# A change to a kernel

A Trainium2 kernel in raw Bass. Each change is traced through the code before it is run; then its result is given, and at the end why.

## The inputs

From the reference program:

~~~python
D_MODEL = 1024
BATCH = 1
SEQ = 128
DEPTH = 2
DEC_BATCH = 1
DEC_SEQ = 512
PAST_LEN = 128
GRID_W = 64
POS_BASE = 10000.0
N_EVEN = (DEPTH + 1) // 2
N_ODD = DEPTH // 2
N_DIR = 2
A_HEADS = 12
A_HEAD_DIM = 64
D_A = A_HEADS * A_HEAD_DIM
DECAY_LORA = 64
AAA_LORA = 64
GATE_LORA = 128
B_GROUPS = 4
B_GROUP_DIM = 64
D_B = B_GROUPS * B_GROUP_DIM
D_C = 512
CONV_WIDTH = 31
D_HEADS = 4
D_HEAD_DIM = 128
D_D = D_HEADS * D_HEAD_DIM
CHUNK = 128
N_EXPERTS = 16
D_EXPERT = 1024
EC_FACTOR = 2
RMS_EPS = 1e-6
LN_EPS = 1e-5
GN_EPS = 64e-5
kernel_name = 'hybrid_rwkv7_fnet_conformer_gmlp_ec_moe_diffusion_step'
~~~

The reference program's inputs, by name, type and shape:

~~~text
x_prompt: float32 [1, 128, 1024]
x_sample: float32 [1, 512, 1024]
state_wkv: float32 [1, 1, 2, 12, 64, 64]
c: float32 [1, 1024]
c_ctx: float32 [1024]
mod_w: float32 [2, 1024, 6144]
mod_b: float32 [2, 6144]
norm_mix: float32 [2, 1024]
norm_ffn: float32 [2, 1024]
final_norm: float32 [1024]
ev_w_in: float32 [1, 1024, 2560]
ev_w_out: float32 [1, 1024, 1024]
ev_mu_rkv: float32 [1, 3, 768]
ev_mu_wag: float32 [1, 3, 1024]
ev_w0: float32 [1, 2, 768]
ev_w1: float32 [1, 2, 1024, 64]
ev_w2: float32 [1, 2, 64, 768]
ev_a0: float32 [1, 2, 768]
ev_a1: float32 [1, 2, 1024, 64]
ev_a2: float32 [1, 2, 64, 768]
ev_g1: float32 [1, 1024, 128]
ev_g2: float32 [1, 128, 768]
ev_k_k: float32 [1, 768]
ev_k_a: float32 [1, 768]
ev_r_k: float32 [1, 12, 64]
ev_gn_w: float32 [1, 768]
ev_gn_b: float32 [1, 768]
od_w_in: float32 [1, 1024, 2048]
od_w_out: float32 [1, 1024, 1024]
od_conv_w: float32 [1, 31, 512]
od_conv_b: float32 [1, 512]
od_cln_g: float32 [1, 512]
od_cln_b: float32 [1, 512]
od_vln_g: float32 [1, 512]
od_vln_b: float32 [1, 512]
od_w_s: float32 [1, 4, 128, 128]
od_b_s: float32 [1, 4, 128]
moe_router: float32 [2, 1024, 16]
moe_router_b: float32 [2, 16]
moe_w_gate: float32 [2, 16, 1024, 1024]
moe_w_up: float32 [2, 16, 1024, 1024]
moe_w_down: float32 [2, 16, 1024, 1024]
~~~

## The kernel

This version passes the check below. Parts that the changes do not touch are left out, as marked.

~~~python
from contextlib import ExitStack, contextmanager
import numpy as np
import concourse.bass as bass
from concourse import mybir
ALU = mybir.AluOpType
ACT = mybir.ActivationFunctionType
AX = mybir.AxisListType
F32 = mybir.dt.float32
F32R = mybir.dt.float32r
U8 = mybir.dt.uint8
U32 = mybir.dt.uint32
P = 128
D = 1024
KC = D // P
NS, NP = 512, 128
T = NS + NP
NT = T // P
ST = NS // P
SEGS = ((0, 0, NS), (1, NS, T))
HP = 6
HD = 64
E = 16
CAPS, CAPP = 2 * NS // E, 2 * NP // E
CAP = CAPS + CAPP
# ... lines 25 to 44 left out
def bcast(ap, axis, n):
    ap = ap.unsqueeze(axis)
    shape = list(ap.shape)
    shape[axis] = n
    return ap.broadcast_to(shape)
def build(nc, t):
    ctx = ExitStack()
    with ctx:
        def sb(name, shape, dt=F32):
            return ctx.enter_context(nc.sbuf_tensor(name, shape, dt))
        lasting, passing = {}, {}
        scope = []
        def sem(name):
            if name.startswith(("slab", "act_done", "dve_done", "pool_done", "sp_done", "pe_done", "swdma")):
                if name not in lasting:
                    lasting[name] = ctx.enter_context(nc.semaphore(name))
                return lasting[name]
            if name not in passing:
                passing[name] = scope[-1].enter_context(nc.semaphore(name))
            return passing[name]
# ... lines 65 to 76 left out
        mod = sb("mod", [P, 2, 6, KC, 2])
        gain = sb("gain", [P, 4, KC, 2])
# ... lines 79 to 82 left out
        tokstat = sb("tokstat", [P, 2, NT])
        route_bias = sb("route_bias", [P, NT, E])
        work = {}
        ps = ctx.enter_context(nc.psum_tensor("ps", [P, 8, 512], F32))
        psf = ps[:, :, :].rearrange("p b n -> p (b n)")
        def pair(q):
            return psf[:, q * 1024:q * 1024 + T]
# ... lines 90 to 141 left out
        def route_add(pe, i, w, src, seg, start=False, stop=False):
# ... lines 143 to 184 left out
        def keep_busy(pe, bank, n):
            for _ in range(n):
                pe.matmul(ps[:, bank, 0:P], ident, ident, start=True, stop=True)
# ... lines 188 to 193 left out
        class Carve:
            def __init__(self, at=0):
                self.at = at
                self.area, self.size = work["area"], work["size"]
            def __call__(self, *shape, parts=P):
                n = int(np.prod(shape))
                ap = self.area[0:parts, self.at:self.at + n]
                self.at += n
                assert self.at <= self.size, self.at
                if len(shape) == 1:
                    return ap
                names = "abcde"[:len(shape)]
                kw = {names[i]: shape[i] for i in range(1, len(shape))}
                return ap.rearrange(f"p ({' '.join(names)}) -> p {' '.join(names)}", **kw)
        ident = C("ident")
        for name in [f"slab{n}" for n in range(8)] + ["slab_free"] + ["act_done", "dve_done", "pool_done", "sp_done", "pe_done"]:
            sem(name)
        act_done, dve_done, pool_done, sp_done = (sem(e + "_done") for e in ("act", "dve", "pool", "sp"))
        @contextmanager
        def mixer_memory(layer):
            with ExitStack() as mem:
# ... lines 215 to 218 left out
                size = 32416
                area = mem.enter_context(nc.sbuf_tensor(f"wk_{layer}", [P, size], F32))
                work.update(area=area, size=size, mix=mix, lora=lora, tables=tables, m8=m8)
# ... lines 222 to 242 stand in the diff
            act.activation(tokstat[:, 0], token_sums(q), ACT.Sqrt, bias=eps[:, 0:1]).then_inc(sem("ms_root"), 1)
# ... lines 244 to 266 left out
        def norm(l, n, prefetch=None):
# ... lines 268 to 302 left out
        def first_weights():
            cv = Carve(PAIR0[0])
            return cv(KC, 3, P), cv(2, P)
        def load_pair0(sp):
            win, w2 = first_weights()
# ... lines 308 to 318 left out
            sp.wait_ge(sem("slab_free"), 1).then_inc(sem("slab_free"), -1)
# ... lines 320 to 331 left out
            last.then_inc(sem("slab_free"), 1)
            if final:
                pe.drain().then_inc(sem("rows_ready"), 1)
        def mod_turn(pe, parts, bank=6):
# ... lines 336 to 343 left out
        def take_mods(dve, a, b, bank=6):
# ... lines 345 to 381 left out
                    sp.sem_inc(sem("slab_free"), RING)
# ... lines 383 to 494 left out
                    def done(*names):
                        act.wait_ge(act_done, 1).then_inc(act_done, -1)
                        for name in names:
                            act.sem_inc(sem(name), 1)
# ... lines 499 to 528 left out
                    def done(n=1):
                        dve.wait_ge(dve_done, n).then_inc(dve_done, -n)
# ... lines 531 to 586 left out
        def even_heads():
# ... lines 588 to 594 left out
            win = ca(KC, 3, P)
# ... lines 596 to 604 left out
            vtok = ca(NT, P)
# ... lines 606 to 608 left out
            lw0 = ca(T)
# ... lines 610 to 614 left out
            stin = ca(2, HD)
# ... lines 616 to 625 stand in the diff
            tri = C("tri").rearrange("p (z n) -> p z n", z=2)
            lv = work["m8"]
# ... lines 628 to 642 left out
            with stage() as block:
# ... lines 644 to 663 left out
                    sp.wait_ge(sem("slab_free"), RING).then_inc(sem("slab_free"), -RING)
# ... lines 665 to 691 left out
                def _(pe):
                    HALF = ((0, HD), (HD, P))
# ... lines 694 to 952 left out
                def _(act):
                    def done(*names):
                        act.wait_ge(act_done, 1).then_inc(act_done, -1)
                        for name in names:
                            act.sem_inc(sem(name), 1)
                    def copy_raw(s, q, *names):
# ... lines 959 to 965 stand in the diff
# ... lines 966 to 1102 left out
                def _(pool):
                    pool.memset(s0, 0.0).then_inc(pool_done, 1)
                    pool.memset(gnv, 0.0).then_inc(pool_done, 1)
                    pool.wait_ge(pool_done, 2).then_inc(pool_done, -2)
# ... lines 1107 to 1113 stand in the diff
                            pool.tensor_copy(out[:, 0:NS + 1:NS], src[:, 1:NS + 2:NS]).then_inc(pool_done, 1)
                            pool.tensor_copy(out[:, NS - 1:T:NP], src[:, NS - 2:T - 1:NP]).then_inc(pool_done, 1)
# ... lines 1116 to 1126 left out
                def _(dve):
                    def done(n=1):
                        dve.wait_ge(dve_done, n).then_inc(dve_done, -n)
# ... lines 1130 to 1140 left out
                    def decay(z, lw=lw):
# ... lines 1142 to 1149 left out
                        dve.tensor_tensor(rel[:, z, :, 1:P + 1], rel[:, z, :, 1:P + 1], bcast(ctr, 2, P), ALU.subtract).then_inc(dve_done, 1)
                        dve.tensor_scalar(rel[:, z, :, 0], ctr, -1.0, None, ALU.mult).then_inc(dve_done, 1)
# ... lines 1152 to 1158 stand in the diff
                        dve.scalar_tensor_tensor(rkv[:, s], out, col("mu", s), src, ALU.mult, ALU.add).then_inc(dve_done, 1)
# ... lines 1160 to 1367 left out
        def out_proj(l):
            with stage() as block:
                @block.sync
# ... lines 1371 to 1376 stand in the diff
                        if m < 2:
                            last = out_chunk(pe, m, HP - 1, False, True)
                        else:
# ... lines 1380 to 1383 left out
                            if m == 4:
# ... lines 1385 to 1390 stand in the diff
                    sum_and_route_next(pe)
# ... lines 1392 to 1400 left out
                def _(dve):
                    fold_router(dve, l)
                    dve.wait_ge(sem("x_back"), 16).then_inc(sem("x_back"), -16)
                    for m in range(KC):
# ... lines 1405 to 1407 left out
                        for r, a, b in SEGS:
                            dve.scalar_tensor_tensor(x[:, m, a:b], pair(OUT_AT[m])[:, a:b], mod[:, l, 2, m, r:r + 1], x[:, m, a:b], ALU.mult, ALU.add).then_inc(dve_done, 1)
# ... lines 1410 to 1500 stand in the diff
                        dve.wait_ge(dve_done, n).then_inc(dve_done, -n)
# ... lines 1502 to 1512 left out
                    dve.tensor_reduce(mx, aff, AX.X, ALU.add).then_inc(dve_done, 1)
                    done()
# ... lines 1515 to 1556 stand in the diff
            XS = (xs0, xs1)
            GATE, UP, DOWN = range(3)
            MATRICES = ((GATE, 0), (UP, 0), (GATE, 1), (UP, 1), (DOWN, 0), (DOWN, 1))
            def bank_of(kind, ee):
                return 4 * ee + (0 if kind == GATE else 2)
            def across(b):
                return ps[:, b:b + 2].rearrange("p b (c s) -> p (b c) s", c=4)[:, :, 0:CAP]
            def spread(b):
                return psf[:, b * 512:b * 512 + NSP]
            def turned_hid(b):
# ... lines 1567 to 1577 stand in the diff
                            sp.wait_ge(sem("slab_free"), 1).then_inc(sem("slab_free"), -1)
                            load_raw(sp, l, i, n)
                        for n in range(RAW):
                            sp.wait_ge(sem("slab_free"), 1).then_inc(sem("slab_free"), -1)
                            load_raw(sp, l, i + 1, n)
# ... lines 1583 to 1589 stand in the diff
                @block.gpsimd
                def _(pool):
# ... lines 1592 to 1604 stand in the diff
                    pool.sem_inc(sem("ys0_free"), 1)
                    pool.sem_inc(sem("ys1_free"), 1)
                    for i in range(E // 2):
                        for ee in range(2):
# ... lines 1609 to 1614 stand in the diff
                            pool.indirect_dma_start(t["ysum"][:, :], bass.IndirectOffsetOnAxis(idx[:, e:e + 1], 0), ys[:, ee], None,
                                                    compute_op=ALU.add).then_inc(sem("swdma_y"), 16)
# ... lines 1617 to 1623 left out
                    pool.wait_ge(sem("ys1_free"), 1).then_inc(sem("ys1_free"), -1)
# ... lines 1625 to 1635 stand in the diff
                        return last
# ... lines 1637 to 1643 stand in the diff
                        return last
# ... lines 1645 to 1655 left out
                                last.then_inc(sem("slab_free"), 1)
# ... lines 1657 to 1661 left out
                        last.then_inc(sem("xs_turned"), 1)
                    def turn_hid(ee):
                        pe.wait_ge(sem("hid_ready"), 1).then_inc(sem("hid_ready"), -1)
                        for k in range(NSP // P):
                            last = pe.transpose(ps[:, 4 * ee + k // 4, (k % 4) * P:(k % 4 + 1) * P], hid[:, k * P:(k + 1) * P], ident)
# ... lines 1667 to 1673 stand in the diff
                        matrix(0, lambda: turn_xs(1))
                        pe.wait_ge(sem("y0_read"), 1).then_inc(sem("y0_read"), -1)
                        matrix(1)
                        pe.wait_ge(sem("xs_ready"), 1).then_inc(sem("xs_ready"), -1)
# ... lines 1678 to 1684 left out
                    pe.wait_ge(sem("xs_ready"), 1).then_inc(sem("xs_ready"), -1)
# ... lines 1686 to 1699 left out
                    keep_busy(pe, 0, 6)
                    sum_x(pe, 1)
# ... lines 1702 to 1711 stand in the diff
                        for q in range(2):
                            act.activation(ys[0:CAPS, ee, 512 * q:512 * q + 512], ps[64 * q:64 * q + CAPS, bank_of(DOWN, ee)], ACT.Copy).then_inc(act_done, 1)
# ... lines 1714 to 1721 left out
                    def copy_hid(ee):
                        act.wait_ge(sem("samples_turned"), 1).then_inc(sem("samples_turned"), -1)
                        act.activation(hid_slots(XS[ee])[0], turned_hid(4 * ee)[0], ACT.Copy).then_inc(sem("hT_ready"), 1)
# ... lines 1725 to 1738 stand in the diff
# ... lines 1739 to 1743 left out
# ... lines 1744 to 1752 stand in the diff
                            dve.wait_ge(dve_done, 1).then_inc(dve_done, -1)
                            for k, (a, b) in enumerate(((0, 512), (512, NSP))):
                                dve.scalar_tensor_tensor(hid[:, a:b], th[:, a:b], half[:, ee, k:k + 1], spread(bank_of(UP, ee))[:, a:b], ALU.mult, ALU.mult).then_inc(dve_done, 1)
                            dve.wait_ge(dve_done, 2).then_inc(dve_done, -2)
# ... lines 1757 to 1772 stand in the diff
                    for m in range(KC):
# ... lines 1774 to 1777 left out
# ... lines 1778 to 1802 stand in the diff
            sq = cv(2, T)
            root = cv(T)
# ... lines 1805 to 1808 left out
            B, A, V_, U = 4, 0, 12, 8
            turned = lambda q: (q + 1) % 3
            place = lambda q: pair(turned(q) if q < 3 else q)
# ... lines 1812 to 1815 left out
# ... lines 1816 to 1828 stand in the diff
# ... lines 1829 to 1835 left out
                    def tile(m, by, ready):
# ... lines 1837 to 1843 stand in the diff
                        for (a, b), s in zip(both, src):
# ... lines 1845 to 1866 left out
                    for c in range(KC):
                        pe.wait_ge(sem("h_sample"), 1).then_inc(sem("h_sample"), -1)
# ... lines 1869 to 1875 stand in the diff
                    tile(A, "dve", "tile_a")
# ... lines 1877 to 1921 left out
                    where = (2, 0, 1)
# ... lines 1923 to 2038 left out
                def _(dve):
# ... lines 2040 to 2059 left out
                    def taps(c, first, last):
                        for k in range(first, last):
                            src = xp[:, c, k:k + WO]
                            to = acc[:, c] if k % 2 == 0 else acc2
# ... lines 2064 to 2088 left out
                    def scale(dst, tag, c):
# ... lines 2090 to 2127 left out
                    for c in range(4):
# ... lines 2129 to 2134 stand in the diff
                            dve.scalar_tensor_tensor(x[:, m, a:b], place(out_place(m))[:, a:b], mod[:, 1, 2, m, r:r + 1], x[:, m, a:b], ALU.mult, ALU.add).then_inc(dve_done, 1)
# ... lines 2136 to 2157 stand in the diff
    p = np.arange(P)
# ... lines 2159 to 2167 left out
    two = np.eye(2)
# ... lines 2169 to 2172 left out
    row = np.concatenate([np.sin(ar), np.cos(ar)]).reshape(4, P, 8).transpose(1, 0, 2)
# ... lines 2174 to 2185 left out
        same = (si // (2 * b) == ti // (2 * b)) & (si // b != ti // b)
# ... lines 2187 to 2191 left out
        both = np.stack([np.cos(a), np.sin(a)], axis=1) / np.sqrt(n * 64.0)
# ... lines 2193 to 2195 left out
def kernel(**inputs):
# ... lines 2197 to 2229 left out
    t["hrow"] = nc.dram_tensor("hrow", (T, D), F32).ap()
    t["xsave"] = nc.dram_tensor("xsave", (D, T), F32).ap()
    t["ysum"] = nc.dram_tensor("ysum", (T, D), F32).ap()
# ... lines 2233 to 2237 left out
~~~

## The check

Each version is built for the chip and then run in the instruction-level simulator with its race detector on. The run must end, and the outputs must be finite and agree with the reference within bounds. A version can fail by a data race, a semaphore race, a deadlock, NaN or inf, wrong values, a read of memory that it has not written, or a refusal by the build. The simulator fills memory that was never written with NaN and refuses most reads of bytes that still belong to an earlier tile.

## Change 1, to the kernel above

~~~diff
--- before.py
+++ after.py
@@ -222,21 +222,26 @@
                 yield
                 work.clear()
         RAW = 6
+        raw = nc.alloc_sbuf_tensor_at("raw", [P, RAW, 4, D], F32, offset=nc.sbuf_usable_end // 32 * 32 - RAW * 4 * D * 4)
+        LOW, HIGH = 7968, 7968 + 4 * 4 * D
+        def slot(l, n):
+            return (n + 2 * l) % RAW
         @contextmanager
         def expert_memory(layer):
             with ExitStack() as mem:
                 def tile(name, shape, dt=F32):
                     work[name] = mem.enter_context(nc.sbuf_tensor(f"{name}_{layer}", shape, dt))
-                tile("raw", [P, RAW, 4, D])
                 tile("xs0", [P, KC, CAPS + 32])
                 tile("xs1", [P, KC, CAPS + 32])
                 tile("rows", [P, NT, D])
                 tile("diag", [P, 2, KC, P])
-                tile("shift", [P, 2, D])
+                tile("low", [P, 2560])
                 tile("idx", [CAP, E + 2], U32)
-                tile("pick", [48, CAPS], U32)
+                tile("pick", [80, CAPS], U32)
+                tile("idx_a", [CAPS, E], U32)
+                tile("first_wins", [CAPS, E], U8)
                 tile("val", [CAP, E + 2])
-                work.update(area=work["raw"][:, RAW - 1:].rearrange("p a c n -> p (a c n)"), size=4 * D)
+                work.update(area=work["low"], size=2560)
                 yield
                 work.clear()
         def root_rates(act, q=3):
@@ -616,10 +621,10 @@
             sout = ca(2, HD)
             stmp = ca(2, P)
             ecc = ca(2, NT)
-            raw, shf, rkv, kk = x[:, 0:2], x[:, 2:4], x[:, 4:7], x[:, 7]
+            proj, shf, rkv, kk = x[:, 0:2], x[:, 2:4], x[:, 4:7], x[:, 7]
             lw = (lw0, kk)
-            icl = (raw[:, 0], shf[:, 0])
-            ysb, yc, ysq, root, gate = raw[:, 0], raw[:, 1], lw0, rkv[:, 1], shf[:, 1]
+            icl = (proj[:, 0], shf[:, 0])
+            ysb, yc, ysq, root, gate = proj[:, 0], proj[:, 1], lw0, rkv[:, 1], shf[:, 1]
             place = (1, 0, 1)
             headones = C("headones")
             eye64 = C("eye64")
@@ -959,7 +964,7 @@
                         act.wait_ge(sem("e_ready"), 1).then_inc(sem("e_ready"), -1)
                         if s == VV:
                             act.wait_ge(sem("r_shifted"), 1).then_inc(sem("r_shifted"), -1)
-                        act.activation(raw[:, place[s]], pair(q), ACT.Copy).then_inc(act_done, 1)
+                        act.activation(proj[:, place[s]], pair(q), ACT.Copy).then_inc(act_done, 1)
                         done("raw_ready", "e_read", *names)
                     def decay_tanh(z, lw=lw, q=None):
                         if z == 0:
@@ -1107,7 +1112,7 @@
                     pool.sem_inc(sem("s0_zero"), 1)
                     with pool.Fori(0, HP) as i:
                         for s in (K, Q, VV):
-                            src, out = raw[:, place[s]], shf[:, place[s]]
+                            src, out = proj[:, place[s]], shf[:, place[s]]
                             pool.wait_ge(sem("raw_ready"), 1).then_inc(sem("raw_ready"), -1)
                             pool.tensor_tensor(out[:, 1:T - 1], src[:, 0:T - 2], src[:, 2:T], ALU.add).then_inc(pool_done, 1)
                             pool.wait_ge(pool_done, 1).then_inc(pool_done, -1)
@@ -1152,7 +1157,7 @@
                         done(2)
                         dve.sem_inc(sem("rel_ready"), 1)
                     def shift(s):
-                        src, out = raw[:, place[s]], shf[:, place[s]]
+                        src, out = proj[:, place[s]], shf[:, place[s]]
                         dve.wait_ge(sem("shf_ready"), 1).then_inc(sem("shf_ready"), -1)
                         dve.scalar_tensor_tensor(out, out, 0.5, src, ALU.mult, ALU.subtract).then_inc(dve_done, 1)
                         done()
@@ -1371,6 +1376,10 @@
                 def _(sp):
                     load_router(sp, l)
                     sp.dma_start(x[:, :, :], t["xsave"].rearrange("(c p) n -> p c n", p=P)).then_inc(sem("x_back"), 16)
+                    load_raw(sp, l, 0, 0)
+                    sp.wait_ge(sem("first_out_used"), 1).then_inc(sem("first_out_used"), -1)
+                    for n in range(1, RAW):
+                        load_raw(sp, l, 0, n)
                 @block.tensor
                 def _(pe):
                     for m in range(KC):
@@ -1385,6 +1394,8 @@
                                 sum_router(pe)
                             for c in range(KC):
                                 last = out_chunk(pe, m, c, c == 0, c == KC - 1)
+                                if m == 2 and c == 0:
+                                    last.then_inc(sem("first_out_used"), 1)
                         last.then_inc(sem("out_ready"), 1)
                         if m == KC - 2:
                             sum_and_route_first(pe)
@@ -1410,91 +1421,96 @@
                         dve.wait_ge(dve_done, 2).then_inc(dve_done, -2)
                         dve.sem_inc(sem("out_read"), 1)
                         dve.sem_inc(sem("x_ready"), 1)
-        def norm_route(l, prefetch):
+        def norm_route(l):
             idx, val, pick, hrow = work["idx"], work["val"], work["pick"], work["rows"]
-            diag, shift = work["diag"], work["shift"]
+            diag, idx_a, first_wins = work["diag"], work["idx_a"][:, :], work["first_wins"][:, :]
             cv = Carve()
+            zero = cv(D)
             aff = cv(NT, E)
             lg = cv(NT, E)
             mx = cv(NT)
             warm = cv(1)
-            left = cv(NS, parts=48)
-            vi = cv(2, CAPS, parts=48)
+            HALF_N = NS // 2
+            left = cv(3, HALF_N, parts=80)
+            vi = cv(2, CAPS, parts=80)
+            turned_vi = cv(2, CAPS, parts=80)
             m8v = vi[:, 1]
-            zero = cv(D)
+            A, B, PR = slice(0, E), slice(32, 32 + E), slice(64, 64 + E)
             with stage() as block:
                 @block.sync
                 def _(sp):
-                    prefetch(sp)
-                    sp.wait_ge(sem("zero_ready"), 1).then_inc(sem("zero_ready"), -1)
+                    if l == 1:
+                        load_raw(sp, l, 0, RAW - 2)
                     for tt in range(NT):
-                        sp.dma_start(t["ysum"][tt * P:(tt + 1) * P, :], zero).then_inc(sem("rows_out"), 16)
-                    for tt in range(NT):
-                        sp.wait_ge(sem("hrow_ready"), 1).then_inc(sem("hrow_ready"), -1)
+                        sp.wait_ge(sem("hrow_ready"), 2).then_inc(sem("hrow_ready"), -2)
                         sp.dma_start(t["hrow"][tt * P:(tt + 1) * P, :], hrow[:, tt]).then_inc(sem("rows_out"), 16)
-                    sp.wait_ge(sem("rows_out"), 32 * NT).then_inc(sem("rows_out"), -32 * NT)
                 @block.gpsimd
                 def _(pool):
-                    pool.memset(zero, 0.0).then_inc(pool_done, 1)
+                    for r in range(2):
+                        pool.tensor_tensor(diag[:, r], bcast(ident, 1, KC), bcast(gain[:, 2 * l + 1, :, r], 2, P), ALU.mult).then_inc(sem("diag_ready"), 1)
+                        if r == 0:
+                            pool.memset(left[:, 0], -1.0).then_inc(sem("left_ready"), 1)
                     pool.memset(idx[:, E:], 0).then_inc(pool_done, 1)
                     pool.memset(val[:, E:], 0.0).then_inc(pool_done, 1)
-                    pool.memset(left, -1.0).then_inc(pool_done, 1)
-                    pool.memset(vi, 0.0).then_inc(pool_done, 1)
-                    pool.wait_ge(pool_done, 5).then_inc(pool_done, -5)
-                    pool.sem_inc(sem("zero_ready"), 1)
-                    pool.sem_inc(sem("left_ready"), 1)
-                    for r in range(2):
-                        pool.tensor_tensor(diag[:, r], bcast(ident, 1, KC), bcast(gain[:, 2 * l + 1, :, r], 2, P), ALU.mult).then_inc(sem("diag_ready"), 1)
-                    pool.wait_ge(sem("shift_kept"), 4).then_inc(sem("shift_kept"), -4)
-                    for tt in range(NT):
-                        pool.wait_ge(sem("hrow_scaled"), 2).then_inc(sem("hrow_scaled"), -2)
-                        pool.tensor_tensor(hrow[:, tt], hrow[:, tt], shift[:, tt // ST], ALU.add).then_inc(sem("hrow_ready"), 1)
+                    pool.memset(zero, 0.0).then_inc(pool_done, 1)
+                    pool.wait_ge(pool_done, 3).then_inc(pool_done, -3)
+                    pool.wait_ge(sem("rows_out"), 16 * NT).then_inc(sem("rows_out"), -16 * NT)
+                    pool.wait_ge(sem("idx_ready"), 1).then_inc(sem("idx_ready"), -1)
+                    for ee in range(2):
+                        fetch_rows(pool, ee, ee)
                 @block.tensor
                 def _(pe):
-                    def turn_shift(n):
-                        for k in range(4):
-                            last = pe.matmul(ps[:, n, k * P:(k + 1) * P], bcast(mod[:, l, 3, 4 * (n % 2) + k, n // 2], 1, P), ident, start=True, stop=True)
-                        last.then_inc(sem("turned"), 1)
                     def turn_x(n):
                         tt = n // 2
-                        pe.wait_ge(sem("turned_read"), 1).then_inc(sem("turned_read"), -1)
+                        if n == 0 or n == 2 * ST:
+                            pe.wait_ge(sem("diag_ready"), 1).then_inc(sem("diag_ready"), -1)
+                        if n >= 4:
+                            pe.wait_ge(sem("turned_read"), 1).then_inc(sem("turned_read"), -1)
                         for k in range(4):
                             c = 4 * (n % 2) + k
                             last = pe.matmul(ps[:, n % 4, k * P:(k + 1) * P], x[:, c, tt * P:(tt + 1) * P], diag[:, tt // ST, c], start=True, stop=True)
                         last.then_inc(sem("turned"), 1)
-                    for n in range(4):
-                        turn_shift(n)
+                    keep_busy(pe, 4, 7)
+                    turn_x(0)
+                    turn_x(1)
                     pe.wait_ge(sem("aff_ready"), 1).then_inc(sem("aff_ready"), -1)
-                    for tt in range(ST):
-                        pe.transpose(ps[0:E, 5, tt * P:(tt + 1) * P], aff[:, tt], ident)
-                    pe.matmul(ps[32:32 + E, 6, 0:P], aff[:, ST], ident, start=True, stop=True, tile_position=(0, 32)).then_inc(sem("affT_ready"), 1)
-                    pe.wait_ge(sem("diag_ready"), 2).then_inc(sem("diag_ready"), -2)
-                    for n in range(10):
+                    for tt in range(2):
+                        last = pe.matmul(ps[B, 6, tt * P:(tt + 1) * P], aff[:, 2 + tt], ident, start=True, stop=True, tile_position=(0, 32))
+                    last.then_inc(sem("second_turned"), 1)
+                    pe.matmul(ps[PR, 4, 0:P], aff[:, ST], ident, start=True, stop=True, tile_position=(0, 64))
+                    for tt in range(2):
+                        last = pe.transpose(ps[A, 5, tt * P:(tt + 1) * P], aff[:, tt], ident)
+                    last.then_inc(sem("first_turned"), 1)
+                    for n in range(2, 2 * NT):
                         turn_x(n)
                     pe.wait_ge(sem("turned_read"), 4).then_inc(sem("turned_read"), -4)
+                    keep_busy(pe, 0, 14)
                     pe.wait_ge(sem("picked"), 1).then_inc(sem("picked"), -1)
                     for k in range(2):
-                        pe.transpose(ps[0:CAPS, 4, k * E:(k + 1) * E], vi[0:E, k], ident[0:E, 0:E])
-                        last = pe.matmul(ps[CAPS:CAP, 4, k * E:(k + 1) * E], vi[32:32 + E, k, 0:CAPP], ident[32:32 + E, 32:32 + E], start=True, stop=True, tile_position=(32, 64))
+                        pe.matmul(ps[0:CAPS, 4, k * E:(k + 1) * E], vi[A, k], ident[A, A], start=True, stop=True)
+                        pe.matmul(ps[0:CAPS, 4, (2 + k) * E:(3 + k) * E], turned_vi[B, k], ident[B, B], start=True, stop=True, tile_position=(32, 0))
+                        last = pe.matmul(ps[CAPS:CAP, 4, k * E:(k + 1) * E], vi[PR, k, 0:CAPP], ident[PR, PR], start=True, stop=True, tile_position=(64, 64))
                     last.then_inc(sem("chosen_ready"), 1)
+                    keep_busy(pe, 0, 6)
                 @block.scalar
                 def _(act):
                     act.activation(tokstat[:, 0], route_sums()[:, :, E], ACT.Sqrt, bias=eps[:, 0:1]).then_inc(sem("ms_root"), 1)
                     act.activation(warm, eps[:, 0:1], ACT.Exp)
                     act.wait_ge(sem("lg_ready"), 1).then_inc(sem("lg_ready"), -1)
                     act.activation(aff, lg, ACT.Exp).then_inc(sem("exp_done"), 1)
-                    for n in range(4):
-                        act.wait_ge(sem("turned"), 1).then_inc(sem("turned"), -1)
-                        act.activation(shift[:, n // 2, 512 * (n % 2):512 * (n % 2) + 512], ps[:, n], ACT.Copy).then_inc(act_done, 1)
+                    def kept():
                         act.wait_ge(act_done, 1).then_inc(act_done, -1)
                         act.sem_inc(sem("turned_read"), 1)
-                        act.sem_inc(sem("shift_kept"), 1)
-                    for n in range(10):
+                        act.sem_inc(sem("hrow_ready"), 1)
+                    act.wait_ge(sem("second_turned"), 1).then_inc(sem("second_turned"), -1)
+                    act.wait_ge(sem("left_ready"), 1).then_inc(sem("left_ready"), -1)
+                    act.activation(left[B, 0], ps[B, 6, 0:HALF_N], ACT.Copy).then_inc(sem("second_left"), 1)
+                    for n in range(2 * NT):
                         act.wait_ge(sem("turned"), 1).then_inc(sem("turned"), -1)
-                        act.activation(hrow[:, n // 2, 512 * (n % 2):512 * (n % 2) + 512], ps[:, n % 4], ACT.Identity, scale=tokstat[:, 1, n // 2:n // 2 + 1]).then_inc(act_done, 1)
-                        act.wait_ge(act_done, 1).then_inc(act_done, -1)
-                        act.sem_inc(sem("turned_read"), 1)
-                        act.sem_inc(sem("hrow_scaled"), 1)
+                        act.activation(hrow[:, n // 2, 512 * (n % 2):512 * (n % 2) + 512], ps[:, n % 4], ACT.Copy, scale=tokstat[:, 1, n // 2:n // 2 + 1]).then_inc(act_done, 1)
+                        if n:
+                            kept()
+                    kept()
                 @block.vector
                 def _(dve):
                     def done(n=1):
@@ -1515,42 +1531,67 @@
                     dve.reciprocal(mx, mx).then_inc(dve_done, 1)
                     done()
                     dve.tensor_tensor(aff, aff, bcast(mx, 2, E), ALU.mult).then_inc(sem("aff_ready"), 1)
-                    dve.wait_ge(sem("left_ready"), 1).then_inc(sem("left_ready"), -1)
-                    dve.wait_ge(sem("affT_ready"), 1).then_inc(sem("affT_ready"), -1)
-                    dve.tensor_copy(left[0:E], ps[0:E, 5]).then_inc(dve_done, 1)
-                    dve.tensor_copy(left[32:32 + E, 0:NP], ps[32:32 + E, 6, 0:P]).then_inc(dve_done, 1)
+                    dve.wait_ge(sem("first_turned"), 1).then_inc(sem("first_turned"), -1)
+                    dve.wait_ge(sem("second_left"), 1).then_inc(sem("second_left"), -1)
+                    dve.tensor_copy(left[A, 0], ps[A, 5, 0:HALF_N]).then_inc(dve_done, 1)
+                    dve.tensor_copy(left[PR, 0, 0:NP], ps[PR, 4, 0:NP]).then_inc(dve_done, 1)
                     done(2)
+                    def at(n):
+                        return (80 if n < CAPP // 8 else 32 + E), slice(8 * n, 8 * n + 8)
+                    def where(n):
+                        top, k = at(n)
+                        dve.max_index(pick[0:top, k], m8v[0:top, k], left[0:top, n % 3]).then_inc(dve_done, 1)
                     for n in range(CAPS // 8):
-                        top = 48 if n < CAPP // 8 else E
-                        at = slice(8 * n, 8 * n + 8)
-                        dve.max(m8v[0:top, at], left[0:top]).then_inc(dve_done, 1)
-                        done()
-                        dve.max_index(pick[0:top, at], m8v[0:top, at], left[0:top]).then_inc(dve_done, 1)
+                        top, k = at(n)
+                        dve.max(m8v[0:top, k], left[0:top, n % 3]).then_inc(sem("found"), 1)
+                        if n:
+                            where(n - 1)
+                        dve.wait_ge(sem("found"), 1).then_inc(sem("found"), -1)
                         if n < CAPS // 8 - 1:
-                            dve.match_replace(left[0:top], m8v[0:top, at], left[0:top], -1.0).then_inc(dve_done, 1)
-                            done()
-                        done()
-                    dve.tensor_copy(vi[0:E, 0], pick[0:E]).then_inc(dve_done, 1)
-                    dve.tensor_scalar(vi[32:32 + E, 0, 0:CAPP], pick[32:32 + E, 0:CAPP], float(NS), None, ALU.add).then_inc(dve_done, 1)
+                            dve.match_replace(left[0:top, (n + 1) % 3], m8v[0:top, k], left[0:top, n % 3], -1.0).then_inc(sem("without"), 1)
+                            dve.wait_ge(sem("without"), 1).then_inc(sem("without"), -1)
+                    where(CAPS // 8 - 1)
+                    done(CAPS // 8)
+                    dve.tensor_copy(vi[A, 0], pick[A]).then_inc(dve_done, 1)
+                    dve.tensor_scalar(turned_vi[B, 0], pick[B, ::-1], float(HALF_N), None, ALU.add).then_inc(dve_done, 1)
+                    dve.tensor_copy(turned_vi[B, 1], m8v[B, ::-1]).then_inc(dve_done, 1)
+                    dve.tensor_scalar(vi[PR, 0, 0:CAPP], pick[PR, 0:CAPP], float(NS), None, ALU.add).then_inc(dve_done, 1)
+                    done(4)
+                    dve.sem_inc(sem("picked"), 1)
+                    got = ps[0:CAP, 4, 0:4 * E].rearrange("p (h k e) -> p h k e", h=2, k=2)
+                    dve.wait_ge(sem("chosen_ready"), 1).then_inc(sem("chosen_ready"), -1)
+                    dve.tensor_copy(val[0:CAPS, 0:E], got[0:CAPS, 0, 1]).then_inc(dve_done, 1)
+                    dve.tensor_copy(idx[0:CAPS, 0:E], got[0:CAPS, 1, 0]).then_inc(dve_done, 1)
+                    dve.tensor_copy(idx_a, got[0:CAPS, 0, 0]).then_inc(dve_done, 1)
+                    dve.tensor_copy(idx[CAPS:CAP, 0:E], got[CAPS:CAP, 0, 0]).then_inc(dve_done, 1)
+                    dve.tensor_scalar(val[CAPS:CAP, 0:E], got[CAPS:CAP, 0, 1], 0.5, None, ALU.mult).then_inc(dve_done, 1)
+                    done(5)
+                    dve.tensor_tensor(first_wins, val[0:CAPS, 0:E], got[0:CAPS, 1, 1], ALU.is_ge).then_inc(dve_done, 1)
+                    done()
+                    dve.copy_predicated(idx[0:CAPS, 0:E], first_wins, idx_a).then_inc(dve_done, 1)
+                    dve.tensor_tensor(val[0:CAPS, 0:E], val[0:CAPS, 0:E], got[0:CAPS, 1, 1], ALU.max).then_inc(dve_done, 1)
                     done(2)
-                    dve.sem_inc(sem("picked"), 1)
-                    dve.wait_ge(sem("chosen_ready"), 1).then_inc(sem("chosen_ready"), -1)
-                    dve.tensor_copy(idx[:, 0:E], ps[0:CAP, 4, 0:E]).then_inc(dve_done, 1)
-                    dve.tensor_scalar(val[:, 0:E], ps[0:CAP, 4, E:2 * E], 0.5, None, ALU.mult).then_inc(dve_done, 1)
-                    done(2)
+                    dve.sem_inc(sem("idx_ready"), 1)
+                    dve.tensor_scalar(val[0:CAPS, 0:E], val[0:CAPS, 0:E], 0.5, None, ALU.mult).then_inc(dve_done, 1)
+                    done()
         def load_raw(sp, l, i, n):
             name, ee = (("moe_w_gate", 0), ("moe_w_up", 0), ("moe_w_gate", 1), ("moe_w_up", 1), ("moe_w_down", 0), ("moe_w_down", 1))[n // 2]
             w = t[name][l].rearrange("(q e) (k c p) n -> q e k p c n", e=2, k=2, p=P)
             src = w[i, ee, n % 2] if isinstance(i, int) else w[bass.ds(i, 1), ee, n % 2].rearrange("a p c n -> p (a c) n")
-            sp.dma_start(work["raw"][:, n % RAW], src).then_inc(sem(f"slab{n % RAW}"), 16)
+            sp.dma_start(raw[:, slot(l, n)], src).then_inc(sem(f"slab_raw{slot(l, n)}"), 16)
+        def fetched_rows():
+            return h[:, :, :].rearrange("p c n -> p (c n)")[0:CAP, 2 * D:4 * D].rearrange("p (e n) -> p e n", e=2)
+        def fetch_rows(pool, ee, e):
+            idx = work["idx"]
+            pool.indirect_dma_start(fetched_rows()[:, ee], None, t["hrow"][:, :], bass.IndirectOffsetOnAxis(idx[:, e:e + 1], 0)).then_inc(sem(f"swdma_x{ee}"), 16)
         def experts(l):
-            raw, xs0, xs1, rows, idx, val = (work[k] for k in ("raw", "xs0", "xs1", "rows", "idx", "val"))
+            xs0, xs1, rows, idx, val = (work[k] for k in ("xs0", "xs1", "rows", "idx", "val"))
             NSP = 512 + 256
             ys = rows[0:CAP, 0:2]
             hf = h[:, :, :].rearrange("p c n -> p (c n)")
             hid = hf[:, 0:NSP]
             th = hf[:, D:D + NSP]
-            xtok = hf[0:CAP, 2 * D:4 * D].rearrange("p (e n) -> p e n", e=2)
+            xtok = fetched_rows()
             half = hf[:, 4 * D:4 * D + 4].rearrange("p (e s) -> p e s", s=2)
             vals = hf[:, 4 * D + 4:4 * D + 4 + 2 * (E + 2)].rearrange("p (e s) -> p e s", s=2)
             total = rows
@@ -1567,11 +1608,15 @@
                 return ps[:, b].rearrange("p (j h t) -> p j h t", j=4, h=2), ps[:, b + 1, 0:256].rearrange("p (k g t) -> p k g t", k=2, g=4)
             def hid_slots(xs):
                 return xs[:, :, 0:CAPS].rearrange("p (h j) t -> p j h t", h=2), xs[:, :, CAPS:].rearrange("p (g k) t -> p k g t", g=4)
+            zero = Carve()(D)
             with stage() as block:
                 @block.sync
                 def _(sp):
                     sp.wait_ge(sem("first_rows"), 1).then_inc(sem("first_rows"), -1)
-                    load_raw(sp, l, 0, RAW - 1)
+                    if l == 1:
+                        load_raw(sp, l, 0, RAW - 1)
+                    for tt in range(NT):
+                        sp.dma_start(t["ysum"][tt * P:(tt + 1) * P, :], zero).then_inc(sem("swdma_zero"), 16)
                     sp.wait_ge(sem("slab_free"), 1).then_inc(sem("slab_free"), -1)
                     with sp.Fori(0, E // 2 - 1) as i:
                         for n in range(RAW, 12):
@@ -1583,7 +1628,11 @@
                     for n in range(RAW, 12):
                         sp.wait_ge(sem("slab_free"), 1).then_inc(sem("slab_free"), -1)
                         load_raw(sp, l, E // 2 - 1, n)
-                    sp.wait_ge(sem("slab_free"), RAW - 1).then_inc(sem("slab_free"), 1 - RAW)
+                    if l == 0:
+                        load_odd(sp)
+                        sp.wait_ge(sem("slab_free"), RAW - 5).then_inc(sem("slab_free"), 5 - RAW)
+                    else:
+                        sp.wait_ge(sem("slab_free"), RAW - 1).then_inc(sem("slab_free"), 1 - RAW)
                     sp.wait_ge(sem("all_added"), 1).then_inc(sem("all_added"), -1)
                     for q in range(4):
                         sp.dma_start(total[:, :, q * 256:(q + 1) * 256], t["ysum"].rearrange("(t p) n -> p t n", p=P)[:, :, q * 256:(q + 1) * 256]).then_inc(sem(f"total{q}"), 16)
@@ -1592,13 +1641,11 @@
                     fetched = [l * (E // 2 + 1) * 16] * 2
                     added = l * E * 16
                     def fetch(ee, e):
-                        pool.indirect_dma_start(xtok[:, ee], None, t["hrow"][:, :], bass.IndirectOffsetOnAxis(idx[:, e:e + 1], 0)).then_inc(sem(f"swdma_x{ee}"), 16)
+                        fetch_rows(pool, ee, e)
                     def here(ee):
                         fetched[ee] += 16
                         pool.wait_ge(sem(f"swdma_x{ee}"), fetched[ee])
                         pool.sem_inc(sem(f"xtok{ee}"), 1)
-                    fetch(0, 0)
-                    fetch(1, 1)
                     here(0)
                     here(1)
                     pool.sem_inc(sem("first_rows"), 1)
@@ -1609,6 +1656,8 @@
                             pool.wait_ge(sem(f"xtok{ee}_free"), 1).then_inc(sem(f"xtok{ee}_free"), -1)
                             fetch(ee, 2 * i + 2 + ee)
                             here(ee)
+                        if i == 0:
+                            pool.wait_ge(sem("swdma_zero"), 16 * NT).then_inc(sem("swdma_zero"), -16 * NT)
                         for ee in range(2):
                             pool.wait_ge(sem(f"ys{ee}_ready"), 1).then_inc(sem(f"ys{ee}_ready"), -1)
                             e = 2 * i + ee
@@ -1625,11 +1674,12 @@
                 @block.tensor
                 def _(pe):
                     def slab_in(m, k):
-                        pe.wait_ge(sem(f"slab{(2 * m + k) % RAW}"), 16).then_inc(sem(f"slab{(2 * m + k) % RAW}"), -16)
+                        name = f"slab_raw{slot(l, 2 * m + k)}"
+                        pe.wait_ge(sem(name), 16).then_inc(sem(name), -16)
                     def samples(m, c):
                         kind, ee = MATRICES[m]
                         for to in (0, 64):
-                            last = pe.matmul(ps[to:to + CAPS, bank_of(kind, ee)], XS[ee][:, c, 0:CAPS], raw[:, (2 * m + c // 4) % RAW, c % 4, 8 * to:8 * to + 512],
+                            last = pe.matmul(ps[to:to + CAPS, bank_of(kind, ee)], XS[ee][:, c, 0:CAPS], raw[:, slot(l, 2 * m + c // 4), c % 4, 8 * to:8 * to + 512],
                                              start=c == 0, stop=c == KC - 1, tile_position=(0, to))
                             if c == 0 and to == 0 and m % 2 == 0:
                                 last.then_inc(sem("slab_free"), 1)
@@ -1637,7 +1687,7 @@
                     def prompts(m, c):
                         kind, ee = MATRICES[m]
                         for to in range(0, P, 32):
-                            last = pe.matmul(ps[to:to + 32, bank_of(kind, ee) + 1, 0:256], XS[ee][:, c, CAPS:], raw[:, (2 * m + c // 4) % RAW, c % 4, 8 * to:8 * to + 256],
+                            last = pe.matmul(ps[to:to + 32, bank_of(kind, ee) + 1, 0:256], XS[ee][:, c, CAPS:], raw[:, slot(l, 2 * m + c // 4), c % 4, 8 * to:8 * to + 256],
                                              start=c == 0, stop=c == KC - 1, tile_position=(0, to))
                             if c == 0 and to == 0 and m % 2 == 1:
                                 last.then_inc(sem("slab_free"), 1)
@@ -1667,7 +1717,7 @@
                             if k == 3:
                                 last.then_inc(sem("samples_turned"), 1)
                         last.then_inc(sem("prompts_turned"), 1)
-                    keep_busy(pe, 7, 18)
+                    keep_busy(pe, 7, 12)
                     turn_xs(0)
                     with pe.Fori(0, E // 2) as i:
                         pe.wait_ge(sem("xs_ready"), 1).then_inc(sem("xs_ready"), -1)
@@ -1702,10 +1752,6 @@
                     turn_sums(pe)
                 @block.scalar
                 def _(act):
-                    def copy_xs(ee):
-                        act.wait_ge(sem("xs_turned"), 1).then_inc(sem("xs_turned"), -1)
-                        act.sem_inc(sem(f"xtok{ee}_free"), 1)
-                        act.activation(XS[ee][:, :, 0:CAP], across(4 * ee), ACT.Copy).then_inc(sem("xs_ready"), 1)
                     def take_y(ee):
                         act.wait_ge(sem("acc_ready"), 1).then_inc(sem("acc_ready"), -1)
                         act.wait_ge(sem(f"ys{ee}_free"), 1).then_inc(sem(f"ys{ee}_free"), -1)
@@ -1725,14 +1771,10 @@
                     def two_experts(first):
                         if not first:
                             take_y(1)
-                        copy_xs(1)
                         for ee in range(2):
                             tanh_gate(ee)
                             copy_hid(ee)
                         take_y(0)
-                        copy_xs(0)
-                    act.wait_ge(sem("pads_zero"), 1).then_inc(sem("pads_zero"), -1)
-                    copy_xs(0)
                     act.sem_inc(sem("y0_read"), 1)
                     act.sem_inc(sem("y1_read"), 1)
                     two_experts(True)
@@ -1744,9 +1786,17 @@
                     copy_sums(act)
                 @block.vector
                 def _(dve):
+                    def shift_xs(ee):
+                        dve.wait_ge(sem("xs_turned"), 1).then_inc(sem("xs_turned"), -1)
+                        dve.sem_inc(sem(f"xtok{ee}_free"), 1)
+                        for r, a, b in ((0, 0, CAPS), (1, CAPS, CAP)):
+                            dve.tensor_tensor(XS[ee][:, :, a:b], across(4 * ee)[:, :, a:b], bcast(mod[:, l, 3, :, r], 2, b - a), ALU.add).then_inc(dve_done, 1)
+                        dve.wait_ge(dve_done, 2).then_inc(dve_done, -2)
+                        dve.sem_inc(sem("xs_ready"), 1)
                     def two_experts(which):
                         dve.tensor_copy(half, vals[:, which]).then_inc(dve_done, 1)
                         dve.wait_ge(dve_done, 1).then_inc(dve_done, -1)
+                        shift_xs(1)
                         for ee in range(2):
                             dve.wait_ge(sem("tanh_ready"), 1).then_inc(sem("tanh_ready"), -1)
                             dve.scalar_tensor_tensor(th, th, 1.0, spread(bank_of(GATE, ee)), ALU.add, ALU.mult).then_inc(dve_done, 1)
@@ -1757,16 +1807,17 @@
                             dve.sem_inc(sem("hid_ready"), 1)
                             dve.wait_ge(sem("prompts_turned"), 1).then_inc(sem("prompts_turned"), -1)
                             dve.tensor_copy(hid_slots(XS[ee])[1], turned_hid(4 * ee)[1]).then_inc(sem("hT_ready"), 1)
+                        shift_xs(0)
                     dve.memset(vals, 0.0).then_inc(dve_done, 1)
                     for xs in XS:
                         dve.memset(xs[:, :, CAPS:], 0.0).then_inc(dve_done, 1)
                     dve.wait_ge(dve_done, 3).then_inc(dve_done, -3)
-                    dve.sem_inc(sem("pads_zero"), 1)
                     for q in range(2):
                         dve.tensor_copy(vals[64 * q:64 * q + CAPS, :, 0], val[0:CAPS]).then_inc(dve_done, 1)
                     for q in range(4):
                         dve.tensor_copy(vals[32 * q:32 * q + CAPP, :, 1], val[CAPS:CAP]).then_inc(dve_done, 1)
                     dve.wait_ge(dve_done, 6).then_inc(dve_done, -6)
+                    shift_xs(0)
                     two_experts(slice(0, 2))
                     with dve.Fori(0, E // 2 - 1) as i:
                         two_experts(bass.ds(2 * i + 2, 2))
@@ -1778,25 +1829,28 @@
                         dve.sem_inc(sem("sum_read"), 1)
                         dve.sem_inc(sem("x_ready"), 1)
         def load_odd(sp):
-            for q in (1, 0, 3, 2):
-                sp.dma_start(odd_weights()[:, q], t["od_w_in"][:, q * 512:(q + 1) * 512].rearrange("(c p) n -> p c n", p=P)).then_inc(sem(f"slab{4 + q}"), 16)
-        def odd_weights():
-            return Carve(4 * T)(4, KC, 512)
+            for q in ODD_AT:
+                sp.wait_ge(sem("slab_free"), 1).then_inc(sem("slab_free"), -1)
+                sp.dma_start(odd_weights(q), t["od_w_in"][:, q * 512:(q + 1) * 512].rearrange("(c p) n -> p c n", p=P)).then_inc(sem(f"slab{4 + q}"), 16)
+        ODD_AT = (1, 0, 3, 2)
+        def odd_weights(q):
+            return raw[:, ODD_AT.index(q)].rearrange("p k n -> p (k n)").rearrange("p (c n) -> p c n", c=KC)
         def odd_mixer():
             PADW = 15
             W = T + 4 * PADW
             WO = W - 2 * PADW
             OFF = NS + 2 * PADW
             mix = work["mix"]
-            win = odd_weights()
-            wout = win[:, 0:2].rearrange("p q c n -> p (q c n)").rearrange("p (q c n) -> p q c n", q=4, c=KC)
+            win = [odd_weights(q) for q in range(4)]
+            wout = raw[:, 0:2].rearrange("p s k n -> p (s k n)").rearrange("p (q c n) -> p q c n", q=4, c=KC)
             cv = Carve()
             vn = cv(4, T)
-            cv = Carve(4 * T + 4 * KC * 512)
             xp = cv(4, W)
+            vtok = cv(NT, 512)
+            assert cv.at <= LOW
+            cv = Carve(HIGH)
             acc = cv(4, WO)
             acc2 = cv(WO)
-            vtok = cv(NT, 512)
             ws = cv(4, P)
             bs = cv(4, P, parts=1)
             th = cv(2, T)
@@ -1816,13 +1870,15 @@
             with stage() as block:
                 @block.sync
                 def _(sp):
-                    load_odd(sp)
                     sp.dma_start(ws, t["ws"].rearrange("p (h n) -> p h n", h=4)).then_inc(sem("ws_in"), 16)
                     sp.dma_start(bs, t["bs"].rearrange("a (h n) -> a h n", h=4)).then_inc(sem("ws_in"), 16)
                     load_router(sp, 1)
                     sp.wait_ge(sem("ab_done"), 1).then_inc(sem("ab_done"), -1)
                     for q in range(4):
                         sp.dma_start(wout[:, q], t["od_w_out"][:, q * 256:(q + 1) * 256].rearrange("(c p) n -> p c n", p=P)).then_inc(sem("wout_in"), 16)
+                    sp.wait_ge(sem("mixers_done"), 1).then_inc(sem("mixers_done"), -1)
+                    for n in range(4):
+                        load_raw(sp, 1, 0, n)
                 @block.tensor
                 def _(pe):
                     reader = []
@@ -1837,7 +1893,7 @@
                         q = take(by)
                         for a, b in both:
                             for c in range(KC):
-                                last = pe.matmul(place(q)[:, a:b], win[:, m // 4, c, m % 4 * P:(m % 4 + 1) * P], h[:, c, a:b], start=c == 0, stop=c == KC - 1)
+                                last = pe.matmul(place(q)[:, a:b], win[m // 4][:, c, m % 4 * P:(m % 4 + 1) * P], h[:, c, a:b], start=c == 0, stop=c == KC - 1)
                         last.then_inc(sem(ready), 1)
                     def mean(c, src, tag):
                         pe.wait_ge(sem(tag + "_in"), 1).then_inc(sem(tag + "_in"), -1)
@@ -1869,7 +1925,7 @@
                         pe.wait_ge(sem("h_prompt"), 1).then_inc(sem("h_prompt"), -1)
                         for m, q in zip((B, B + 1), first):
                             for a, b in both:
-                                last = pe.matmul(place(q)[:, a:b], win[:, m // 4, c, m % 4 * P:(m % 4 + 1) * P], h[:, c, a:b], start=c == 0, stop=c == KC - 1)
+                                last = pe.matmul(place(q)[:, a:b], win[m // 4][:, c, m % 4 * P:(m % 4 + 1) * P], h[:, c, a:b], start=c == 0, stop=c == KC - 1)
                             if c == KC - 1:
                                 last.then_inc(sem("tile_b"), 1)
                     pe.wait_ge(sem("slab4"), 16).then_inc(sem("slab4"), -16)
@@ -2129,6 +2185,7 @@
                         scale(cd, "c", c)
                     for c in range(4):
                         mix_c(c)
+                    dve.sem_inc(sem("mixers_done"), 1)
                     for m in range(KC):
                         dve.wait_ge(sem("out_ready"), 1).then_inc(sem("out_ready"), -1)
                         for r, a, b in SEGS:
@@ -2136,22 +2193,17 @@
                         dve.wait_ge(dve_done, 2).then_inc(dve_done, -2)
                         dve.sem_inc(sem("dve_read"), 1)
                         dve.sem_inc(sem("x_ready"), 1)
-        def fill(l):
-            def go(sp):
-                for n in range(RAW - 1):
-                    load_raw(sp, l, 0, n)
-            return go
         with mixer_memory(0):
             opening()
             even_heads()
             out_proj(0)
         with expert_memory(0):
-            norm_route(0, fill(0))
+            norm_route(0)
             experts(0)
         with mixer_memory(1):
             odd_mixer()
         with expert_memory(1):
-            norm_route(1, fill(1))
+            norm_route(1)
             experts(1)
             norm(None, None)
 def _constants():
~~~

### Trace

1. Hunks in order.
- Memory: `raw` becomes a fixed tensor at the top of SBUF, six slots of 16 KiB per partition; `slot(l, n)` rotates by 2 per layer; expert tiles gain `low`, `idx_a`, `first_wins`; `pick` has 80 rows.
- Even heads: local `raw` renamed `proj`.
- `out_proj`: loads layer 0's six slabs, with new `first_out_used`.
- `norm_route`: shift turns removed, selection split into two halves of 256 tokens, three `left` buffers, first row fetch issued here.
- `load_raw`: semaphores `slab_raw0..5`.
- `experts`: ysum zeroing moved here, `load_odd` moved here, `copy_xs` on ScalarE replaced by `shift_xs` on VectorE.
- Odd mixer: weights in slots 0 to 3, layer 1 prefetch after `mixers_done`.

2. Does the ring count still balance? TensorE raises `slab_free` 96 times (8 × 12). SP takes 1, then 7 × 12 = 84, then 6: 91. For l = 0, `load_odd` takes 4 and the tail `RAW - 5` = 1; for l = 1 the tail takes 5. Both reach 96. Raise 92 shows that the last n = 6 (slot 0) was read, and raise 95 n = 9 (slot 3). `load_odd` fills slots 0, 1, 2, 3 in that order. TensorE matmuls complete in program order, so each overwrite follows its last read.

3. Initial slabs. Layer 0: n = 0..5, all in `out_proj`, slots 0..5. Layer 1: n = 0..3 to slots 2, 3, 4, 5 in the odd mixer, n = 4 to slot 0 in `norm_route`, n = 5 to slot 1 in `experts`. Six each, and `slab_in` waits on the same `slot(l, 2 * m + k)`. The prefix "slab" makes these names lasting.

4. Overlap with the mixer area. LOW = 7968, HIGH = 24352. Odd: vn 2560 + xp 2800 + vtok 2560 = 7920, below LOW. From HIGH, the visible carves acc 2680, acc2 670, ws 512, bs 512, th 1280, sq 1280 and root 640 end at 31926 of 32416; unprinted carves get 490. The old visible sum was 31878, so growth is 48 floats. The area base is left out, so its alignment with `raw` cannot be formed.

5. Are slots 2..5 free at `mixers_done`? Slots 2, 3 hold q = 3 and q = 2, slots 4, 5 the acc region. VectorE raises it after `mix_c(3)`. The tail of `mix_c` is unprinted. `wout` covers slots 0 and 1, which hold q = 1 and q = 0, loaded after `ab_done`; that matches tiles B = 4.. and A = 0...

6. `out_proj`: slots 1 to 5 wait for the m = 2, c = 0 matmul, after which m = 0, 1 are done. Where later `out_chunk` weights and slot 0's earlier contents lie is left out.

7. `norm_route` space: 1024 + 80 + 80 + 5 + 1 + 768 + 128 + 128 = 2214 of 2560. `zero = Carve()(D)` in `experts` names the same first 1024 floats, untouched since the memset.

8. Turn loop. TensorE waits `diag_ready` at n = 0 and n = 8 (r = 0, 1). `turned_read`: waits at n = 4..9 (6) plus 4 = 10; ScalarE's lagging `kept()` runs 9 + 1 = 10. `hrow_ready`: 10 raises, five waits of 2. ScalarE is FIFO, so the kept lag of one names the older activation. `tokstat[:, 1]` precedes: `second_turned` follows `aff_ready`.

9. Could the early `keep_busy(pe, 4, 7)` hit the route sums? Their bank is unprinted; the old kernel wrote bank 4 only late. Nothing printed places sums there, while `q=3` for token sums suggests banks 6 and 7. Left open.

10. `left`: GPSIMD fills all 80 rows of buffer 0, ScalarE writes B after `left_ready`, VectorE writes A and PR after `second_left`, hence after the memset. n = 0: max on buffer 0, replace into 1. n = 1: max on 1, `where(0)` on 0, replace into 2, top 80 both times. n = 2: top 48, replace into 0, whose reader `where(0)` went before a replace already awaited. n = 7: no replace. found 8/8, without 7/7, `done(8)` for eight `where`s. Unwritten rows of buffers 1, 2 are never read.

11. The missing memset of `vi`: TensorE reads A (all 64 columns of both planes), PR columns 0:16, and `turned_vi[B]`. All are written: m8v PR by n = 0, 1, plane 0 by the copies. No NaN enters.

12. Merge: A descending against B reversed; the elementwise maximum of two sorted 64-lists yields exactly the top 64. B's tokens add 256. `got[.., h, k]` is column (2h + k)·16, as written. `is_ge`, then `copy_predicated`, each after `done`; at most one PSUM input each. The 0.5 comes after the comparison.

13. PSUM: the chosen matmuls use row tiles 0 and 32 into bank 4, partitions 0:64. The Trainium skill's PSUM page says that TensorE writes from different row tiles into one bank and quadrant can collide. The old code used different quadrants here. Columns are disjoint and program order holds; on silicon this is a genuine risk, and whether the check's detector reports pairs within one engine's queue is not shown.

14. First fetch: GPSIMD waits `rows_out` 80 and `idx_ready`, then fills h columns 2048:4096, which nothing printed in that stage uses. `here` counts 1 + 8 = 9 fetches per ee, matching `E // 2 + 1`. ysum zeroing gives 5 × 16 = 80, awaited at i = 0 before the first scatter.

15. `shift_xs(0)` overwrites XS[0] without ScalarE's former `acc_ready` wait. Does DOWN 0 still read it? `xs_turned` rides on TensorE's last transpose; if `turn_xs(0)` comes after matrix 4, completion order closes it. The call lies in unprinted lines; XS[1] is closed by `matrix(0, lambda: turn_xs(1))`, after the previous matrix 5. Shapes: [P, 8, 64] and [P, 8, 16] against mod column r. The pads are zeroed on VectorE and awaited before the shift, so `pads_zero` has no reader left.

16. Deadlock: VectorE takes xs(0), xs(1), the two gates, xs(0); TensorE makes them in that order, and `xtok_free`, which GPSIMD needs, is raised at once. Nothing closes a cycle.

17. Operand rules: Copy with a per-partition scale and `::-1` slices are new; the VectorE page admits step -1, and ACTIVATE takes pointer scales.

18. No certain fault appears. The riskiest access is the XS[0] overwrite, closed by `dve.wait_ge(sem("xs_turned"), 1)` if the turn follows DOWN 0; next are the row-tile writes in bank 4. The forecast is a pass, with a race as the likeliest alternative.

Verdict before the run: it passes the check (chance of passing: 71 in 100).

### Result

The version failed with a data race.

~~~text
PsumBankConflict: PSUM bank conflict (core 0): PE WRITE(ps) and the earlier PE WRITE(ps) both use PSUM bank 4, partitions 0-31, and nothing orders them: the earlier instruction is PE instruction #6056 and engine PE is only synchronized with PE instructions through #6041. PSUM collision: two Tensor Engine matmuls from different row tiles (stationary operands at SBUF partitions 0 and 32, tiling mode 32x64) write the same PSUM bank quadrant (partitions 0-63 and 0-63) without ordering. The PE array runs different row tiles of one tiling mode concurrently; on trn2 this is NRT error 1004 (PSUM_COLLISION) at 4 or more fp32 columns per matmul and silently wrong sums at 1-2 columns.
Prior Instruction I-10705 :  PE Matmult out=[dt.float32@ps_set+2048:[[4096, 64], [1, 16]]] in=[dt.float32@cst_set:[[273, 16], [1, 16]], dt.float32@low_0_set+1958:[[2560, 16], [1, 64]]] start_tensor_calc=True stop_tensor_calc=True tile_size=(32, 64) tile_position=(0, 0) 
Current Instruction I-10706 :  PE Matmult out=[dt.float32@ps_set+2080:[[4096, 64], [1, 16]]] in=[dt.float32@cst_set+8768:[[273, 16], [1, 16]], dt.float32@low_0_set+84006:[[2560, 16], [1, 64]]] start_tensor_calc=True stop_tensor_calc=True tile_size=(32, 64) tile_position=(32, 0) 
~~~

## Trying a fix

Step 13 found it: I-10705 is the `vi[A, 0]` matmul, row tile 0, and I-10706 the `turned_vi[B, 0]` matmul, row tile 32; both write bank 4, partitions 0-63. The second half needs its own bank; bank 5 is already read out before `picked`, so no wait is added.

~~~diff
--- before.py
+++ after.py
@@ -1489,5 +1489,5 @@
                     for k in range(2):
                         pe.matmul(ps[0:CAPS, 4, k * E:(k + 1) * E], vi[A, k], ident[A, A], start=True, stop=True)
-                        pe.matmul(ps[0:CAPS, 4, (2 + k) * E:(3 + k) * E], turned_vi[B, k], ident[B, B], start=True, stop=True, tile_position=(32, 0))
+                        pe.matmul(ps[0:CAPS, 5, k * E:(k + 1) * E], turned_vi[B, k], ident[B, B], start=True, stop=True, tile_position=(32, 0))
                         last = pe.matmul(ps[CAPS:CAP, 4, k * E:(k + 1) * E], vi[PR, k, 0:CAPP], ident[PR, PR], start=True, stop=True, tile_position=(64, 64))
                     last.then_inc(sem("chosen_ready"), 1)
@@ -1559,5 +1559,5 @@
                     done(4)
                     dve.sem_inc(sem("picked"), 1)
-                    got = ps[0:CAP, 4, 0:4 * E].rearrange("p (h k e) -> p h k e", h=2, k=2)
+                    got = ps[0:CAP, 4:6, 0:2 * E].rearrange("p h (k e) -> p h k e", k=2)
                     dve.wait_ge(sem("chosen_ready"), 1).then_inc(sem("chosen_ready"), -1)
                     dve.tensor_copy(val[0:CAPS, 0:E], got[0:CAPS, 0, 1]).then_inc(dve_done, 1)
~~~

Row tile 32 now writes bank 5 alone, while row tiles 0 and 64 share bank 4 in different quadrants. `got[.., 1, k]` names bank 5, columns 16k, as written, and `chosen_ready` still follows all six matmuls. Partitions 64:80 of bank 5 are never read through `got`. The remaining risk is a later fault that this one hid: the merge, the `XS[0]` overwrite, the moved loads or the odd mixer's new layout. Chance of passing: 77 in 100.

The patched version passed the check.

The run confirms that the patched version passes the simulator check; it was not run on a chip. The patch cures the fault: the `B` products leave the bank that row tile 0 writes. It adds no wait and keeps the split selection, at the price of one more bank in the merge. Bank 6 would also serve, since ScalarE's copy for `second_left` is done with it before `picked`.

## Why change 1 failed

The deciding rule comes from the PSUM page of the Trainium skill: different row tiles of one tiling mode may not write one bank × quadrant at once, and queue order does not separate them. Before the change the product of row tile 32 went to `ps[CAPS:CAP, 4, ...]`, partitions 64 to 79, another quadrant than row tile 0's output. A chip would be harmed: the page measured the error at four or more fp32 columns, and these matmuls have 16.

The trace in hindsight. Step 13 reached the fault and then left it open. It named the collision rule and the kernel's earlier use of different quadrants, then wrote "Columns are disjoint and program order holds" and did not settle whether the detector looks within one engine's queue.

Neither point protects the pair. The rule forbids the same bank × quadrant, not the same bytes, and the Trainium skill's TensorE page shows different row tiles running concurrently although matmuls start and complete in queue order. `tile_position=(32, 0)` beside an output at `ps[0:CAPS, 4, ...]`, right after a row tile 0 product into the same quadrants, was enough to forecast this failure.

Step 18 therefore wrongly found no certain fault and forecast a pass, and it ranked this pair second, calling the XS[0] overwrite riskiest. That suspicion lies in code which the patch does not touch, and the patched version passed the simulator check. The sums recounted in steps 3, 4, 7, 8 and 10 hold.

To carry over. When a change adds a matmul with another row tile, or moves the output of one, list the bank and 32-partition quadrants of each output near it on TensorE's queue. Without a wait or an explicit drain between them, disjoint columns and queue order do not separate different row tiles of one tiling mode in one bank × quadrant.
